# A change to a kernel

A Trainium2 kernel in raw Bass. Each change is traced through the code before it is run; then its result is given, and at the end why.

## The inputs

From the reference program:

~~~python
D_MODEL = 2048
BATCH = 1
SEQ = 512
DEPTH = 1
N_MIXERS = 4
N_SWA = (DEPTH + 3) // N_MIXERS
N_RWKV = (DEPTH + 2) // N_MIXERS
N_MLSTM = (DEPTH + 1) // N_MIXERS
N_FOX = DEPTH // N_MIXERS
SWA_HEAD_DIM = 64
SWA_HEADS = D_MODEL // SWA_HEAD_DIM
SWA_KV_HEADS = SWA_HEADS // 8
SWA_GROUP = SWA_HEADS // SWA_KV_HEADS
SWA_WIDTH = SWA_HEADS * SWA_HEAD_DIM
SWA_KV_WIDTH = SWA_KV_HEADS * SWA_HEAD_DIM
SWA_IN = 2 * SWA_WIDTH + 2 * SWA_KV_WIDTH
SWA_WINDOW = 128
SWA_BLOCK = 128
REL_BUCKETS = 32
REL_MAX_DIST = 128
RWKV_HEAD_DIM = 64
RWKV_HEADS = D_MODEL // RWKV_HEAD_DIM
RWKV_DECAY_LORA = 96
RWKV_AAA_LORA = 96
RWKV_N_MIX = 6
MLSTM_HEADS = 8
MLSTM_V_DIM = D_MODEL // MLSTM_HEADS
MLSTM_QK_DIM = MLSTM_V_DIM // 2
MLSTM_QK_WIDTH = MLSTM_HEADS * MLSTM_QK_DIM
MLSTM_V_WIDTH = MLSTM_HEADS * MLSTM_V_DIM
MLSTM_IN = 2 * MLSTM_QK_WIDTH + 3 * MLSTM_V_WIDTH + 2 * MLSTM_HEADS
MLSTM_CHUNK = 128
FOX_HEAD_DIM = 64
FOX_HEADS = D_MODEL // FOX_HEAD_DIM
FOX_BLOCK = 128
def setup_inputs(seed=0):
    out = dict(first_inputs(seed))
    for name, value in second_inputs(seed + 1).items():
        if name != "x":
            out[name + "_2"] = value
    return out
def setup_inputs(seed=0):
    import zlib
    import numpy as np
    out = dict(_drawn_inputs(seed))
    spreads = {}
    factors = {'swa_norm': 4.499,
     'swa_q_gain': 8.0,
     'swa_k_gain': 8.0,
     'swa_sinks': 8.0,
     'norm_w_2': 3.905,
     'q_norm_w_2': 8.0,
     'k_norm_w_2': 7.46,
     'lambda_q1_2': 4.056,
     'lambda_k1_2': 2.952,
     'subln_w_2': 8.0}
    for name, (base, spread) in spreads.items():
        noise = np.random.default_rng([zlib.crc32(name.encode()), seed]).standard_normal(out[name].shape)
        drawn = base * np.exp(spread * noise) if base else spread * noise
        out[name] = __import__('jax').numpy.asarray(drawn.astype(out[name].dtype))
    for name, factor in factors.items():
        out[name] = (out[name] * factor).astype(out[name].dtype)
    return out
~~~

## The kernel

This version passes the check below. Parts that the changes do not touch are left out, as marked.

~~~python
import math
from contextlib import ExitStack
import numpy as np
import concourse.bass as bass
from concourse import mybir
P = 128
TOK = 512
META = 16
ALL = META + TOK
D = 2048
KC = D // P
NB = TOK // P
QTR = KC // 4
POINTS = 8
HEADS, KV, HD = 32, 4, 64
SWA_K = HEADS * HD
SWA_V = SWA_K + KV * HD
SWA_GATE = SWA_V + KV * HD
UNITS = 4
BUCKETS, MAX_DIST = 32, 128
REL_COLS = 3 * P - 1
REL_PITCH = 4 * P
# ... lines 23 to 39 left out
def shape_constants():
# ... lines 41 to 46 left out
    before = (k < m).astype(f)
# ... lines 48 to 59 left out
    dist = 2 * P - 1 - np.arange(REL_COLS)
# ... lines 61 to 66 left out
    outside = np.broadcast_to(np.where(inside, 0, MASKED).astype(f), (HEADS, REL_COLS))
    return {"c_mats": mats, "c_rope": np.stack([cos, sin]), "c_causal": causal, "c_strict": strict,
            "c_rel": np.stack([onehot, np.ascontiguousarray(outside)])}
def build(nc, x, rel_bias, norm1, w_in1, q_gain1, k_gain1, sinks, w_out1, meta, norm2, w_in2, q_gain2, k_gain2,
          lq1, lk1, lq2, lk2, subln, w_out2, c_mats, c_rope, c_causal, c_strict, c_rel, rel_rows, x1, out):
    with ExitStack() as ctx:
        def sb(name, shape, dt=F32, scope=ctx):
            return scope.enter_context(nc.sbuf_tensor(name, shape, dt))
# ... lines 75 to 84 left out
        ident, head_ones, ones, before = (mats[:, i, :] for i in range(4))
# ... lines 86 to 103 left out
        relw = sb("relw", [BUCKETS, HEADS], scope=rel)
        relc = sb("relc", [BUCKETS, 2, REL_COLS], scope=rel)
        relb = sb("relb", [HEADS, REL_COLS], scope=rel)
        rel.close()
        p1 = sb("p1", [P, 4, 2 * P], scope=one)
        rel_end = sb("rel_end", [P, 160], scope=one)
        sink = sb("sink", [P, 2, HEADS], scope=one)
        sink_u = sb("sink_u", [P, 2, 2, 2], scope=one)
        bias = sb("bias", [P, 2, 2, 2 * P], scope=one)
        kh2 = sb("kh2", [P, KV, TOK], F32R, scope=one)
        kl2 = sb("kl2", [P, KV, TOK], F32R, scope=one)
        v2 = sb("v2", [P, KV, NB, 2, HD], scope=one)
# ... lines 116 to 161 left out
        S = ps("S", [P, 2, TOK])
# ... lines 163 to 176 left out
        rel_mm, rel_ok, rel_out = sem("rel_mm"), sem("rel_ok"), sem("rel_out")
# ... lines 178 to 184 left out
        a_ev = sem("a_ev")
# ... lines 186 to 207 left out
        b_z, b_abs, b_e, b_ln, b_sp, b_lk, b_c, b_a, b_pv, b_zero, b_sum, b_kh, b_kl, b_lh, b_ll, b_out = (
            sem("b_" + n) for n in ("z", "abs", "e", "ln", "sp", "lk", "c", "a", "pv", "zero", "sum", "kh", "kl", "lh", "ll",
                                    "out"))
        exact_ok = sem("exact_ok")
        def after(eng, s, value):
            if not isinstance(value, int) or value > 0:
# ... lines 214 to 219 left out
        x1_v = bass.AP(tensor=x1.tensor, offset=0, ap=[[TOK, P], [P * TOK, KC], [1, TOK]])
        out_v = out.rearrange("(t p) n -> p t n", p=P)
        ds = bass.ds
# ... lines 223 to 226 left out
        DF_PV = {9 + 4 * j: j for j in range(NB)}
        DF_EXP = {2 + 2 * n: n for n in range(2 * NB)}
        DF_W = {5 + 4 * j: j for j in range(NB)}
        DF_PT = {8 + 4 * j: j for j in range(NB)}
        SB_Z = {1 + 4 * n: n for n in range(NB + 1)}
        SB_LK = {2 + 4 * n: n for n in range(NB + 1)}
        SB_C = {5 + 4 * n: n for n in range(NB + 1)}
        SB_SPLIT = {3 + 4 * n: n for n in range(NB + 1)}
        SB_LATER = {7 + 4 * n: n for n in range(NB)}
        SB_A = {6 + 4 * n: n for n in range(NB + 1)}
        SB_PV = {8 + 4 * n: n for n in range(NB + 1)}
        SWA_S = {3: 0, 5: 1, 7: 2, 9: 3}
        SWA_T = {7: 0, 9: 1, 11: 2, 13: 3}
        SWA_PV = {8: 0, 10: 1, 12: 2, 14: 3}
        def sb_tile(n):
            if n < NB:
                t = NB - 1 - n
                return P, META + P * t, P * t
            return META, 0, 0
        block = ctx.enter_context(nc.Block())
        @block.sync
        def _(sp):
            def weights(tile, slot, w_v, col):
                for part, s in enumerate((raw_in[slot], raw_late[slot])):
                    c = slice(part * KC // 2, part * KC // 2 + KC // 2)
                    after(sp, w_lo, 4 * (tile - 2) + 2 * part + 2)
                    sp.dma_start(raw[:, slot, c, :], w_v[:, c, ds(col, P)]).then_inc(s, 16)
            sp.dma_start(mats[:, :, :], c_mats.rearrange("k p m -> p k m")).then_inc(mats_in, 16)
            def x_columns(t):
                sp.dma_start(rows[:, :, TOK * t:TOK * t + TOK], x_v[:, :, TOK * t:TOK * t + TOK]).then_inc(x_in[t], 16)
            def kv_weights(g):
                after(sp, w_lo, 4 * (g - 2) + 4)
                for half, col in enumerate((SWA_K, SWA_V)):
                    sp.dma_start(raw[:, g % 2, :, HD * half:HD * half + HD],
                                 w1_v[:, :, col + HD * g:col + HD * g + HD]).then_inc(raw_in[g % 2], 16)
            x_columns(0)
            kv_weights(0)
            for t in range(1, NB):
# ... lines 265 to 274 stand in the diff
                weights(T_UNIT + 2 * u + 1, 1, w1_v, SWA_GATE + P * (4 * g + i))
            for g in range(KV):
                unit_loads(0, g)
            for i in range(1, UNITS):
                for g in range(KV):
                    unit_loads(i, g)
            def out_loads(first, w_v, residual, store):
                def tile(i, half):
                    c = 2 * i + half
                    weights(first + c, half, w_v, P * c)
                    residual(c, i, half)
                for half in range(2):
                    tile(0, half)
                with sp.Fori(1, KC // 2) as i:
                    for half in range(2):
                        tile(i, half)
                        store(2 * i + half - 2, half)
            def x_tile(c, i, half):
                if isinstance(c, int) and c == 0:
                    sp.wait_ge(a_out, 8 * UNITS)
                after(sp, r_t, c - 1)
                sp.dma_start((chain_sq if half else chain_raw)[:, 0:TOK].rearrange("p (t n) -> p t n", t=NB),
                             x_v[:, :, ds(P * c, P)]).then_inc(r_in[half], 16)
            def x1_store(c, half):
                sp.wait_ge(x1_sum, c + 1)
                sp.dma_start(x1_v[:, ds(c, 1), :].rearrange("p a n -> p (a n)"),
                             mixed[:, ds(c, 1), :].rearrange("p a n -> p (a n)")).then_inc(x1_out, 16)
            def x1_tile(c, i, half):
                if isinstance(c, int) and c == 0:
                    sp.wait_ge(d_out, N2)
                    sp.wait_ge(b_out, N2)
                after(sp, y_raw, c - 1)
                sp.dma_start((chain_sq if half else chain_raw)[:, 0:TOK],
                             x1_v[:, ds(c, 1), :].rearrange("p a n -> p (a n)")).then_inc(y_in[half], 16)
            def out_store(c, half):
                sp.wait_ge(y_sum, c + 1)
                sp.dma_start(out_v[:, :, ds(P * c, P)],
                             (gate_raw if half else gate_e)[:, :].rearrange("p (t n) -> p t n", t=NB)).then_inc(y_out[half], 16)
            def head_load(h, ti):
                weights(T_HEAD + 8 * h + ti, ti % 2, w2_v, TILES2[ti][1] + P * h)
            out_loads(T_OUT1, wo1_v, x_tile, x1_store)
            head_load(0, 0)
            head_load(0, 1)
            for half in range(2):
                x1_store(KC - 2 + half, half)
            for ti in range(2, len(TILES2)):
                if ti != SBQ:
                    head_load(0, ti)
            with sp.Fori(1, N2) as h:
                for ti in range(len(TILES2)):
                    if ti != SBQ:
                        head_load(h, ti)
            sp.wait_ge(x1_out, 16 * KC)
            out_loads(T_OUT2, wo2_v, x1_tile, out_store)
            for half in range(2):
                out_store(KC - 2 + half, half)
            for half in range(2):
                sp.wait_ge(y_out[half], 16 * (KC // 2))
        @block.gpsimd
        def _(pool):
            for col, g in enumerate((q_gain1, k_gain1, q_gain2, k_gain2)):
                for half in range(2):
                    pool.dma_start(gains[HD * half:HD * half + HD, col:col + 1],
                                   g.rearrange("(p a) -> p a", a=1)).then_inc(c_in, 16)
            pool.dma_start(gains[:, 4:5], subln.rearrange("(p a) -> p a", a=1)).then_inc(c_in, 16)
            pool.dma_start(sink[:, 1, :], sinks.rearrange("(a n) -> a n", a=1).broadcast_to([P, HEADS])).then_inc(c_in, 16)
            pool.dma_start(relw[:, :], rel_bias).then_inc(c_in, 16)
            pool.dma_start(relc[:, :, :], c_rel.rearrange("k p m -> p k m")).then_inc(c_in, 16)
            def bias_rows(i, g):
                after(pool, a_neg, 8 * (4 * i + g - 1))
# ... lines 345 to 350 stand in the diff
            def sinks_of(i, g):
                u = 4 * i + g
                after(pool, a_es, 8 * (u - 1))
                pool.tensor_copy(sink_u[:, g % 2, :, :], sink[:, :, ds(8 * g + 2 * i, 2)]).then_inc(sinku_ok, 1)
            for g in range(KV):
                if g:
                    bias_rows(0, g)
                sinks_of(0, g)
            for i in range(1, UNITS):
                for g in range(KV):
                    bias_rows(i, g)
                    sinks_of(i, g)
            pool.wait_ge(a_out, 8 * UNITS)
            pool.dma_start(metar[:, :], meta).then_inc(m_in, 16)
            pool.dma_start(strict, c_strict.rearrange("k p m -> p k m")).then_inc(m_in, 16)
            for n, v in enumerate((lq1, lk1, lq2, lk2)):
                pool.dma_start(lamv[:, n, :], v.rearrange("(a n) -> a n", a=1).broadcast_to([P, HD])).then_inc(m_in, 16)
            pool.dma_start(rope[:, :, :], c_rope.rearrange("k p m -> p k m")).then_inc(c2_in, 16)
            pool.dma_start(causal[:, :], c_causal).then_inc(c2_in, 16)
            def sb_query_weights(h):
                after(pool, w_lo, 4 * (T_HEAD + 8 * h + SBQ - 2) + 4)
                pool.dma_start(raw[:, 0, :, :], w2_v[:, :, ds(P * h, P)]).then_inc(sbq_in, 16)
            sb_query_weights(0)
            with pool.Fori(1, N2) as h:
                sb_query_weights(h)
        @block.tensor
        def _(pe):
            def product(dst, slot, k, cols, last, chunk_done):
                for n, (w, v) in enumerate(((wh, xh), (wh, xl), (wl, xh))):
                    for d, (a, b) in zip(dst, cols):
                        mm = pe.matmul(d, w[:, slot, k, :], v[:, k, a:b], start=(k == 0 and n == 0),
                                       stop=(k == KC - 1 and n == 2))
                if last:
                    mm.then_inc(tile_done, 1)
                elif chunk_done:
                    mm.then_inc(chunk_done, 1)
            def gemm(tile, slot, dst, cols, at_point, chunk_ready=None, chunk_done=None):
                for k in range(KC):
# ... lines 389 to 396 left out
            SPLIT = [(0, ALL // 2), (ALL // 2, ALL)]
            def x_bank(c):
                return S[:, c % 2, :] if c % 4 < 2 else G[:, c % 4, :]
            def x_transpose_in(c):
                if c % 4 == 0:
                    pe.wait_ge(x_in[c // 4], 16)
                if c >= 4:
                    pe.wait_ge(x_lo, c - 3)
                for t in range(NB):
                    mm = pe.transpose(x_bank(c)[:, P * t:P * t + P], rows[:, t, P * c:P * c + P], ident)
                mm.then_inc(t_done, 1)
            def next_chunk(k):
                pe.wait_ge(x_lo, k + 1)
                if k + 4 < KC:
                    x_transpose_in(k + 4)
            pe.wait_ge(mats_in, 16)
            pe.wait_ge(gain_in, 16 * 2)
            pe.transpose(T[:, 0:2 * KC], gain_rows, ident[0:2 * KC, 0:2 * KC]).then_inc(gain_t, 1)
            for c in range(4):
                x_transpose_in(c)
            def first_factors():
                pe.wait_ge(diag_ok, NB)
                for t in range(NB):
                    mm = pe.matmul(O[:, P * t:P * t + P], ones, diag[:, t, :], start=True, stop=True)
                mm.then_inc(rs1_mm, 1)
                pe.wait_ge(c_in, 16 * 12)
                pe.wait_ge(gain_ok, 1)
                pe.matmul(T[0:HEADS, 0:REL_COLS], relw[:, :], relc[:, 0, :], start=True, stop=True).then_inc(rel_mm, 1)
            def kv_stat_of(g):
                pe.wait_ge(kv_raw, g + 1)
                pe.matmul(G[:, g, :], head_ones, chain_sq[:, 0:TOK], start=True, stop=True).then_inc(kv_stat, 1)
            def kv_transpose(g):
                if g:
                    pe.wait_ge(kv_v, g)
                else:
                    pe.wait_ge(rel_ok, 1)
                for t in range(NB):
                    mm = pe.transpose(T[:, P * t:P * t + P], chain_raw[:, P * t:P * t + P], ident)
# ... lines 435 to 445 stand in the diff
                gemm(T_KV + g, g % 2, [G[:, g, :]], PLAIN, at_point, next_chunk if g == 0 else None)
            def swa_stat(u):
                after(pe, q_sq, u + 1)
                after(pe, a_pT, 4 * u)
                for j in range(NB):
                    mm = pe.matmul(G[:, 2, 2 * j:2 * j + 2], chain_sq[:, P * j:P * j + P], head_ones[:, 0:P:HD],
                                   start=True, stop=True)
                mm.then_inc(q_stat, 1)
            def swa_scores(u, g, j):
                a, width = (0, P) if j == 0 else (P * (j - 1), 2 * P)
                if j == 0:
                    after(pe, q_lo, 2 * u + 2)
                    pe.wait_ge(kv_lo, 2 * KV)
                after(pe, a_ev, 4 * u + j - 1)
                for hh in range(2):
                    q_block = qs[:, hh, P * j:P * j + P]
                    dst = S[:, j % 2, 2 * P * hh:2 * P * hh + width]
                    pe.matmul(dst, q_block, kh2[:, g, a:a + width], start=True, stop=False)
                    mm = pe.matmul(dst, q_block, kl2[:, g, a:a + width], start=False, stop=True)
                mm.then_inc(a_s, 1)
            def swa_transpose(u, j):
                after(pe, a_p, 8 * u + 2 * j + 2)
                after(pe, a_pT, 4 * u + j - 1)
                dst = G[:, 2, :] if j % 2 else T[:, :]
                for s in range(1 if j == 0 else 2):
                    for hh in range(2):
                        b = 2 * s + hh
                        mm = pe.transpose(dst[:, P * b:P * b + P], p1[:, 2 * (j % 2) + hh, P * s:P * s + P], ident)
                mm.then_inc(a_t, 1)
            def swa_values(u, g, j):
                after(pe, a_pT, 4 * u + j + 1)
                if j == 0:
                    pe.wait_ge(kv_v, KV)
                    after(pe, a_out, 2 * u - 1)
                elif j == 2:
                    after(pe, a_out, 2 * u)
                dst = (G[:, 3, :] if j >= 2 else O[:, :])[:, 2 * P * (j % 2):2 * P * (j % 2) + 2 * P]
                blocks = [0] if j == 0 else [j - 1, j]
                for s, b in enumerate(blocks):
                    mm = pe.matmul(dst, v2[:, g, b, :, :].rearrange("p a n -> p (a n)"),
                                   pT1[:, j % 2, 2 * P * s:2 * P * s + 2 * P], start=(s == 0),
                                   stop=(s == len(blocks) - 1))
                mm.then_inc(a_pv, 1)
            def swa_step(u, g, m):
                if m == 2:
                    swa_stat(u)
                if m in SWA_T:
                    swa_transpose(u, SWA_T[m])
                if m in SWA_S:
                    swa_scores(u, g, SWA_S[m])
                if m in SWA_PV:
                    swa_values(u, g, SWA_PV[m])
            def swa_window(i, g, attend):
                u, gp = 4 * i + g, window(i, g)[1]
# ... lines 500 to 507 stand in the diff
                after(pe, q_sq, u)
                gemm(T_UNIT + 2 * u, 0, [G[:, 0, :]], PLAIN, query_step)
                if isinstance(u, int) and u == 0:
                    pe.wait_ge(kv_ln, 2)
                after(pe, g_ev, u)
                gemm(T_UNIT + 2 * u + 1, 1, [G[:, 1, :]], PLAIN, lambda p: swa_step(u, g, p))
            for g in range(KV):
                swa_window(0, g, attend=g > 0)
            for i in range(1, UNITS):
                for g in range(KV):
                    swa_window(i, g, attend=True)
            for m in range(8, 16):
                swa_step(4 * UNITS - 1, 3, m)
            def x_transpose(c, half):
                after(pe, r_in[half], 8 * (c - half) + 16)
                after(pe, r_col, c)
                src = chain_sq if half else chain_raw
                for t in range(NB):
                    mm = pe.transpose(T[:, P * t:P * t + P], src[:, P * t:P * t + P], ident)
                mm.then_inc(r_t, 1)
            def meta_transpose():
                pe.wait_ge(meta_rows, 1)
                pe.wait_ge(a_out, 8 * UNITS)
                for c in range(KC):
                    mm = pe.transpose(O[:, META * c:META * c + META], metar[:, P * c:P * c + P], ident[0:META, 0:META])
                mm.then_inc(meta_t, 1)
            def out1_tile(i, half, last=False):
                c = 2 * i + half
                first = isinstance(c, int) and c == 0
                if first:
                    pe.wait_ge(q_lo, 2 * 4 * UNITS)
                    pe.wait_ge(q_sq, 4 * UNITS)
                    pe.wait_ge(g_ev, 4 * UNITS)
                    pe.wait_ge(a_pT, 4 * 4 * UNITS)
                after(pe, x1_sum, c - 1)
                def at_point(p):
                    if p == 4:
                        x_transpose(c, half)
                    if p == 6 and isinstance(c, int) and c == 2:
# ... lines 547 to 564 left out
            def out2_tile(i, half):
                c = 2 * i + half
                first = isinstance(c, int) and c == 0
# ... lines 568 to 696 left out
            def head(h, attend):
                for ti, (name, _, two, with_meta) in enumerate(TILES2):
                    for owner, back in OWNERS2[name]:
                        if owner in ("dfq", "dfk"):
                            after(pe, n_ln, 2 * (h - back) + (1 if owner == "dfq" else 2))
                        elif owner in ("dfg", "sbg"):
# ... lines 703 to 705 left out
                    def at_point(p, ti=ti):
                        if isinstance(h, int) and h == 0 and ti == 0 and p == 6:
# ... lines 708 to 714 left out
                        elif attend:
                            sb_step(h - 1, 8 * ti + p)
                    first = isinstance(h, int) and h == 0 and ti == 0
                    if first:
                        pe.wait_ge(x1_sum, KC - 1)
                    if with_meta and isinstance(h, int) and h == 0 and ti == 1:
# ... lines 721 to 731 left out
        def _(act):
            A = nc.scalar.activation
            KV_LOADS = 2 * 16 * (KV // 2)
# ... lines 735 to 737 left out
            def kv_loaded(g):
                return (raw_in[g % 2], 32 * (g // 2 + 1), "whole") if g < KV else unit_loaded(0, 0)
# ... lines 740 to 763 left out
                act.wait_ge(t_done, c + 1)
                A(xh[:, c, META:ALL], x_bank(c), ACT.Copy, scale=gnorm[:, 0, c:c + 1]).then_inc(x_hi, 1)
            for n, norm in enumerate((norm1, norm2)):
                act.dma_start(gain_rows[KC * n:KC * n + KC, :], norm.rearrange("(c p) -> c p", p=P)).then_inc(gain_in, 16)
            nc.scalar.preload_act_table_set("natural_log_exp_and_others")
            act.wait_ge(sets_ok, 1)
            act.wait_ge(gain_ok, 1)
            for c in range(4):
                x_hi_of(c)
            for quarter in range(4):
                split(0, 0, quarter, kv_loaded(0))
                for c in range(4 + 3 * quarter, 7 + 3 * quarter):
                    x_hi_of(c)
            for quarter in range(4):
                split(0, 1, quarter, kv_loaded(1))
                if quarter < 2:
                    if quarter:
                        act.wait_ge(sq_act, quarter)
                    row_sum(quarter)
            act.wait_ge(sq_act, 2)
            act.wait_ge(sq_dve, 2)
            A(rstd[:, 0, 0:NB], ssq[:, 0, 0:NB], ACT.Ln, bias=eps[:, 0:1], scale=1.0 / D).then_inc(rs_done, 1)
            act.wait_ge(rs_done, 1)
            A(rstd[:, 0, 0:NB], rstd[:, 0, 0:NB], ACT.Exp, scale=-0.5).then_inc(rs_done, 1)
            act.wait_ge(rs1_mm, 1)
            A(rs1[:, :], O[:, :], ACT.Copy).then_inc(rs1_ok, 1)
            def kv_chain(g):
                act.wait_ge(kv_ev, g + 1)
                after(act, kv_t, g)
                A(chain_sq[:, 0:TOK], chain_raw[:, 0:TOK], ACT.Square).then_inc(kv_raw, 1)
            def kv_rstd(g):
                act.wait_ge(kv_stat, g + 1)
                A(chain_rs[:, 0:TOK], G[:, g, :], ACT.Ln, bias=eps[:, 0:1], scale=1.0 / HD).then_inc(kv_ln, 1)
                act.wait_ge(kv_ln, g + 1)
                A(chain_rs[:, 0:TOK], chain_rs[:, 0:TOK], ACT.Exp, scale=-0.5).then_inc(kv_rs, 1)
            def kv_split(g):
                act.wait_ge(kv_n, g + 1)
                for half in range(2):
# ... lines 802 to 815 stand in the diff
                if isinstance(u, int) and u == 0:
                    act.wait_ge(rs1_mm, 1)
                act.wait_ge(kv_stat, KV)
                after(act, q_stat, u)
                A(chain_sq[:, 0:TOK], G[:, 0, :], ACT.Square).then_inc(q_sq, 1)
                for hh in range(2):
                    A(qs[HD * hh:HD * hh + HD, hh, :], G[HD * hh:HD * hh + HD, 0, :], ACT.Copy).then_inc(q_hi, 1)
            def q_rstd(u):
                after(act, q_var, u + 1)
                A(rq[:, 1, :], rq[:, 0, :], ACT.Ln).then_inc(q_ln, 1)
                after(act, q_ln, u + 1)
                after(act, a_ev, 4 * u)
                A(rq[:, 1, :], rq[:, 1, :], ACT.Exp, scale=-0.5).then_inc(q_rs, 1)
            def swa_evict(u, j):
                width = P if j == 0 else 2 * P
                after(act, a_s, 4 * u + j + 1)
                after(act, q_rs, u + 1)
                after(act, a_t, 4 * u + j - 1)
                for hh in range(2):
                    n = 2 * j + hh
                    mm = A(p1[:, 2 * (j % 2) + hh, 0:width], S[:, j % 2, 2 * P * hh:2 * P * hh + width], ACT.Copy,
                           scale=rq[:, 1, n:n + 1])
                mm.then_inc(a_ev, 1)
            def swa_exp(u, g, j):
                width = P if j == 0 else 2 * P
                for hh in range(2):
                    n = 2 * j + hh
                    p = p1[:, 2 * (j % 2) + hh, 0:width]
                    after(act, a_neg, 8 * u + n + 1)
                    A(p, p, ACT.Exp, bias=st1[:, n, 0:1], scale=-1.0, accum_out=st1[:, n, 1:2]).then_inc(a_exp, 1)
                    after(act, sinku_ok, u + 1)
                    A(st1[:, n, 2:3], sink_u[:, g % 2, 1, hh:hh + 1], ACT.Exp, bias=st1[:, n, 0:1]).then_inc(a_es, 1)
            def swa_pT(u, j):
                width = 2 * P if j == 0 else 4 * P
                after(act, a_t, 4 * u + j + 1)
                after(act, a_pv, 4 * u + j - 1)
                A(pT1[:, j % 2, 0:width], (G[:, 2, :] if j % 2 else T[:, :])[:, 0:width], ACT.Copy).then_inc(a_pT, 1)
            def gate_exp(u):
                after(act, g_ev, u + 1)
                after(act, g_ok, u)
                A(gate_e[:, :], gate_in[:, :], ACT.Exp, scale=-1.0).then_inc(g_act, 1)
                after(act, g_act, 3 * u + 1)
                A(gate_e[:, :], gate_e[:, :], ACT.Ln, bias=1.0).then_inc(g_act, 1)
            def gate_sigmoid(u):
                after(act, g_act, 3 * u + 2)
                A(gate_e[:, :], gate_e[:, :], ACT.Exp, scale=-1.0).then_inc(g_act, 1)
            def swa_step(u, g, m):
                if m == 0:
# ... lines 864 to 875 stand in the diff
                    gate_sigmoid(u)
            def swa_window(i, g, attend):
                u = 4 * i + g
# ... lines 879 to 889 stand in the diff
                for m in range(8):
                    swa_step(u, g, m)
                    if m % 2 == 0:
                        split(T_UNIT // 2 + u + 1, 0, m // 2, unit_loaded(u + 1, 0))
            for g in range(KV):
                swa_window(0, g, attend=g > 0)
            for i in range(1, UNITS):
                for g in range(KV):
                    swa_window(i, g, attend=True)
            for m in range(8, 16):
                swa_step(4 * UNITS - 1, 3, m)
            def mixed_hi():
                for c in range(KC):
                    A(xh[:, c, META:ALL], mixed[:, c, :], ACT.Copy).then_inc(split_hi, 1)
            def x_column(c, half):
                after(act, r_t, c + 1)
                after(act, x1_sum, c - 1)
                A((gate_e if half else chain_rs)[:, 0:TOK], T[:, :], ACT.Copy).then_inc(r_col, 1)
            def x1_square(c, half):
                after(act, x1_sum, c + 1)
                after(act, sq_sum, c - 1)
                A((y_col if half else gate_raw)[:, :], mixed[:, ds(c, 1), :].rearrange("p a n -> p (a n)"),
                  ACT.Square).then_inc(sq_col, 1)
            def x1_hi(c):
                act.wait_ge(chunk_free, c + 1) if c < KC - 1 else act.wait_ge(tile_done, T_OUT1 + KC)
                act.wait_ge(x1_sum, c + 1)
                A(xh[:, c, META:ALL], mixed[:, c, :], ACT.Copy, scale=gnorm[:, 1, c:c + 1]).then_inc(x_hi, 1)
            def out1_tile(i, half):
                c = 2 * i + half
                if not (isinstance(c, int) and c == 0):
                    x1_square(c - 1, 1 - half)
                for quarter in range(4):
                    split(T_OUT1 // 2 + i + half, 1 - half, quarter, out_loaded(OUT1_LOADS, i + half, 1 - half))
                x_column(c, half)
            def meta_sums():
                act.wait_ge(m_in, 16 * 6)
                junk = S[0:META, :, :].rearrange("p a b -> p (a b)")
                for half in range(2):
# ... lines 928 to 1082 left out
            def head(h, attend):
                for ti in range(len(TILES2)):
                    for p in range(POINTS):
# ... lines 1086 to 1089 left out
                        elif attend:
# ... lines 1091 to 1093 left out
                        if isinstance(h, int) and h == 0 and ti == 0 and p == 7:
# ... lines 1095 to 1108 left out
            def out2_tile(i, half, last=False):
# ... lines 1110 to 1114 left out
                elif not (isinstance(i, int) and i == 0):
# ... lines 1116 to 1129 left out
        def _(dve):
# ... lines 1131 to 1156 left out
                    x_lo_of(c)
            for quarter in range(4):
                split(0, 1, quarter)
                if quarter < 2:
                    if quarter:
                        dve.wait_ge(sq_dve, quarter)
                    row_sum(2 + quarter)
            dve.wait_ge(rs_done, 2)
            for t in range(NB):
                V.tensor_scalar(diag[:, t, :], ident, rstd[:, 0, t:t + 1], None, ALU.mult).then_inc(diag_ok, 1)
            V.tensor_scalar(row_eps[:, :], ssq[:, 0, 0:NB], EPS / D, EPS * EPS, ALU.mult, ALU.add)
            dve.wait_ge(c_in, 16 * 12)
            V.tensor_tensor(gains[:, 1:2], gains[:, 1:2], gains[:, 0:1], ALU.mult)
            V.tensor_scalar(gains[:, 2:3], gains[:, 2:3], HD ** -0.5, None, ALU.mult)
            V.tensor_scalar(gains[:, 4:5], gains[:, 4:5], 1.0 - LAM_INIT, None, ALU.mult)
            V.tensor_scalar(sink[:, 0, :], sink[:, 1, :], -1.0, None, ALU.mult).then_inc(sink_ok, 1)
            dve.wait_ge(rel_mm, 1)
            V.scalar_tensor_tensor(out=relb[:, :], in0=T[0:HEADS, 0:REL_COLS], scalar=HD ** 0.5, in1=relc[:, 1, :],
                                   op0=ALU.mult, op1=ALU.add).then_inc(rel_ok, 1)
            def kv_evict(g):
                dve.wait_ge(tile_done, g + 1)
                dve.wait_ge(rs1_ok, 1)
                after(dve, kv_t, g)
                after(dve, kv_n, g)
                V.tensor_tensor(chain_raw[:, 0:TOK], G[:, g, :], rs1[:, :], ALU.mult).then_inc(kv_ev, 1)
            def kv_finish(g):
                dve.wait_ge(kv_rs, g + 1)
                if g:
                    dve.wait_ge(kv_lo, 2 * g)
                V.scalar_tensor_tensor(out=qn[0:HD, :], in0=chain_raw[0:HD, 0:TOK], scalar=gains[0:HD, 1:2],
                                       in1=chain_rs[0:HD, 0:TOK], op0=ALU.mult, op1=ALU.mult).then_inc(kv_n, 1)
                dve.wait_ge(kv_t, g + 1)
                V.tensor_copy(v2[:, g, :, :, :], T[:, :].rearrange("p (t a n) -> p t a n", t=NB, a=2)[:, :, 1:2, :]
                              .broadcast_to([P, NB, 2, HD])).then_inc(kv_v, 1)
            def kv_split(g):
                for half in range(2):
                    dve.wait_ge(kv_hi, 2 * g + 1 + half)
                    V.tensor_tensor(kl2[HD * half:HD * half + HD, g, :], qn[0:HD, :], kh2[0:HD, g, :].bitcast(F32),
# ... lines 1195 to 1205 stand in the diff
            def swa_bias(i, u, g, j):
                width = P if j == 0 else 2 * P
                if j == 0:
                    after(dve, bias_in[g % 2], 16 * (2 * i + g // 2 + 1))
                    after(dve, sinku_ok, u + 1)
                after(dve, a_ev, 4 * u + j + 1)
                for hh in range(2):
                    n = 2 * j + hh
                    p = p1[:, 2 * (j % 2) + hh, 0:width]
                    V.tensor_tensor_reduce(p, p, bias[:, g % 2, hh, 2 * P - width:2 * P], -HD ** -0.5,
                                           sink_u[:, g % 2, 0, hh:hh + 1], ALU.add, ALU.min,
                                           st1[:, n, 0:1]).then_inc(a_neg, 1)
            def swa_scale(u, j):
                width = P if j == 0 else 2 * P
                for hh in range(2):
                    n = 2 * j + hh
                    p = p1[:, 2 * (j % 2) + hh, 0:width]
                    after(dve, a_es, 8 * u + n + 1)
                    V.tensor_tensor(st1[:, n, 3:4], st1[:, n, 1:2], st1[:, n, 2:3], ALU.add).then_inc(a_mid, 1)
                    after(dve, a_mid, 16 * u + 2 * n + 1)
                    V.reciprocal(st1[:, n, 4:5], st1[:, n, 3:4]).then_inc(a_mid, 1)
                    after(dve, a_mid, 16 * u + 2 * n + 2)
                    V.tensor_scalar(p, p, st1[:, n, 4:5], None, ALU.mult).then_inc(a_p, 1)
            def swa_out(i, u, g, half):
                after(dve, g_ok, u + 1)
                after(dve, a_pv, 4 * u + 2 * half + 2)
                src = (G[:, 3, :] if half else O[:, :]).rearrange("p (b a n) -> p b a n", b=2, a=2)
                for hh in range(2):
                    lo, hi = HD * hh, HD * hh + HD
                    of = lambda t: t.rearrange("p (b n) -> p b n", b=2)
                    mm = V.tensor_tensor(
                        of(mixed[lo:hi, ds(4 * g + i, 1), 2 * P * half:2 * P * half + 2 * P]
                           .rearrange("p a n -> p (a n)")),
                        src[lo:hi, :, hh:hh + 1, :].rearrange("p b a n -> p b (a n)"),
                        of(sg1[lo:hi, 2 * P * half:2 * P * half + 2 * P]), ALU.mult)
                mm.then_inc(a_out, 1)
            def gate_finish(u):
                after(dve, g_act, 3 * u + 3)
                after(dve, a_out, 2 * u)
                V.tensor_tensor(sg1[:, :], gate_in[:, :], gate_e[:, :], ALU.mult).then_inc(g_ok, 1)
            def gate_evict(u):
                after(dve, tile_done, T_UNIT + 2 * u + 2)
                after(dve, g_ok, u)
                V.tensor_tensor(gate_in[:, :], G[:, 1, :], rs1[:, :], ALU.mult).then_inc(g_ev, 1)
            def swa_step(i, u, g, m):
                if m == 0:
                    for hh in range(2):
                        lo, hi = HD * hh, HD * hh + HD
                        after(dve, q_hi, 2 * u + 1 + hh)
                        V.tensor_tensor(qs[HD - lo:P - lo, hh, :], G[lo:hi, 0, :], qs[lo:hi, hh, :].bitcast(F32),
                                        ALU.subtract).then_inc(q_lo, 1)
                if m == 2:
                    after(dve, q_stat, u + 1)
                    after(dve, q_ln, u)
                    of = lambda t: t.rearrange("p (j h) -> p j h", j=NB)
                    V.scalar_tensor_tensor(out=of(rq[:, 0, :]), in0=of(G[:, 2, 0:2 * NB]), scalar=1.0 / HD,
                                           in1=row_eps[:, :].rearrange("p (j a) -> p j a", a=1).broadcast_to([P, NB, 2]),
                                           op0=ALU.mult, op1=ALU.add).then_inc(q_var, 1)
                if m - 3 in SWA_S:
                    swa_scale(u, SWA_S[m - 3])
                if m - 1 in SWA_S:
                    swa_bias(i, u, g, SWA_S[m - 1])
                if m == 8:
                    gate_evict(u)
                if m == 12:
                    gate_finish(u)
                if m in (13, 15):
                    swa_out(i, u, g, m // 14)
            def swa_window(i, g, attend):
                u = 4 * i + g
                ip, gp = window(i, g)
# ... lines 1277 to 1287 stand in the diff
                for m in range(8):
                    swa_step(i, u, g, m)
                    if m % 2 == 0:
                        split(T_UNIT // 2 + u + 1, 0, m // 2)
            for g in range(KV):
                swa_window(0, g, attend=g > 0)
            for i in range(1, UNITS):
                for g in range(KV):
                    swa_window(i, g, attend=True)
            for m in range(8, 16):
                swa_step(UNITS - 1, 4 * UNITS - 1, 3, m)
            def mixed_lo(base):
                for c in range(KC):
                    dve.wait_ge(split_hi, base + c + 1)
                    V.tensor_tensor(xl[:, c, META:ALL], mixed[:, c, :], xh[:, c, META:ALL].bitcast(F32),
                                    ALU.subtract).then_inc(split_lo, 1)
            def x1_add(c, half):
                after(dve, tile_done, T_OUT1 + c + 1)
                after(dve, r_col, c + 1)
                if isinstance(c, int) and c == 0:
                    dve.wait_ge(split_lo, KC)
                V.tensor_tensor(mixed[:, ds(c, 1), :].rearrange("p a n -> p (a n)"), G[:, half, :],
                                (gate_e if half else chain_rs)[:, 0:TOK], ALU.add).then_inc(x1_sum, 1)
            def x1_squares(c, half):
                after(dve, sq_col, c + 1)
                sq = (y_col if half else gate_raw)[:, :]
                if isinstance(c, int) and c == 0:
                    V.tensor_copy(x1_sq[:, :], sq).then_inc(sq_sum, 1)
                else:
                    dve.wait_ge(sq_sum, c)
                    V.tensor_tensor(x1_sq[:, :], x1_sq[:, :], sq, ALU.add).then_inc(sq_sum, 1)
            def x1_lo(c):
                dve.wait_ge(x_hi, KC + c + 1)
                V.scalar_tensor_tensor(out=xl[:, c, META:ALL], in0=mixed[:, c, :], scalar=gnorm[:, 1, c:c + 1],
                                       in1=xh[:, c, META:ALL].bitcast(F32), op0=ALU.mult,
                                       op1=ALU.subtract).then_inc(x_lo, 1)
            def out1_tile(i, half):
                c = 2 * i + half
                for quarter in range(4):
                    split(T_OUT1 // 2 + i + half, 1 - half, quarter)
                if not (isinstance(c, int) and c == 0):
# ... lines 1329 to 1344 left out
            def meta_columns():
                dve.wait_ge(meta_t, 1)
                meta_cols = later[:, 0:META * KC].rearrange("p (c m) -> p c m", c=KC)
                V.tensor_tensor(meta_cols, O[:, 0:META * KC].rearrange("p (c m) -> p c m", c=KC),
                                gnorm[:, 1, :].rearrange("p (c a) -> p c a", a=1).broadcast_to([P, KC, META]),
# ... lines 1350 to 1516 left out
            def head(h, attend):
                for ti in range(len(TILES2)):
                    for p in range(POINTS):
# ... lines 1520 to 1523 left out
                        elif attend:
# ... lines 1525 to 1527 left out
                    if isinstance(h, int) and h == 0 and ti == 0:
# ... lines 1529 to 1560 left out
def kernel(**inputs):
# ... lines 1562 to 1573 left out
    args.append(nc.dram_tensor("rel_rows", (HEADS * P + 1, REL_PITCH), F32, kind="Internal").ap())
# ... lines 1575 to 1579 left out
~~~

## The check

Each version is built for the chip and then run in the instruction-level simulator with its race detector on. The run must end, and the outputs must be finite and agree with the reference within bounds. A version can fail by a data race, a semaphore race, a deadlock, NaN or inf, wrong values, a read of memory that it has not written, or a refusal by the build. The simulator fills memory that was never written with NaN and refuses most reads of bytes that still belong to an earlier tile. The race detector takes semaphore waits and drains, with what follows from them, as order. Queue order serves between TensorE's matmuls and transposes, except in the row-tile case below; on another engine it does not order a compute instruction's write after an earlier compute instruction's read, whatever the distance. It also counts as data races, when nothing orders them, two engines on one PSUM bank and 32-partition quadrant, reads included; two matmuls from different row tiles of one tiling mode into one bank and quadrant; and two Pool instructions in which different Q7 cores both read or both write the same 16 partitions, the cores being counted from each operand's start partition. A wait on an engine's compute instruction covers its earlier compute instructions. Most reads of SBUF or PSUM bytes last written under another tensor's name are refused, padding included.

## Change 1, to the kernel above

~~~diff
--- before.py
+++ after.py
@@ -265,10 +265,6 @@
                 x_columns(t)
             for g in range(1, KV):
                 kv_weights(g)
-            sp.wait_ge(rel_ok, 1)
-            sp.dma_start(bass.AP(tensor=rel_rows.tensor, offset=0,
-                                 ap=[[P * REL_PITCH, HEADS], [REL_PITCH + 1, P], [1, REL_COLS]]),
-                         relb[:, :].rearrange("h (a n) -> h a n", a=1).broadcast_to([HEADS, P, REL_COLS])).then_inc(rel_out, 16)
             def unit_loads(i, g):
                 u = 4 * i + g
                 weights(T_UNIT + 2 * u, 0, w1_v, P * (4 * g + i))
@@ -345,6 +341,10 @@
                 pool.dma_start(bias[:, g % 2, :, :],
                                rel_rows[ds((8 * g + 2 * i) * P, 2 * P), P - 1:3 * P - 1]
                                .rearrange("(h p) c -> p h c", p=P)).then_inc(bias_in[g % 2], 16)
+            pool.wait_ge(rel_ok, 1)
+            pool.dma_start(bass.AP(tensor=rel_rows.tensor, offset=0,
+                                   ap=[[P * REL_PITCH, HEADS], [REL_PITCH + 1, P], [1, REL_COLS]]),
+                           relb[:, :].rearrange("h (a n) -> h a n", a=1).broadcast_to([HEADS, P, REL_COLS])).then_inc(rel_out, 16)
             pool.wait_ge(rel_out, 16)
             bias_rows(0, 0)
             pool.wait_ge(sink_ok, 1)
@@ -435,11 +435,11 @@
                 mm.then_inc(kv_t, 1)
             for g in range(KV):
                 def at_point(p, g=g):
-                    if g == 1 and p == 1:
+                    if g == 1 and p == 3:
                         first_factors()
-                    if g and p == 3:
+                    if g and p == 5:
                         kv_stat_of(g - 1)
-                    if g and p == 4:
+                    if g and p == 6:
                         kv_transpose(g - 1)
                 if g == 1:
                     pe.wait_ge(x_lo, KC)
@@ -500,8 +500,8 @@
                 def query_step(p):
                     if attend:
                         swa_step(u - 1, gp, 8 + p)
-                    elif p in (3, 4):
-                        (kv_stat_of if p == 3 else kv_transpose)(KV - 1)
+                    elif p in (5, 6):
+                        (kv_stat_of if p == 5 else kv_transpose)(KV - 1)
                 if isinstance(u, int) and u < 2:
                     pe.wait_ge(kv_ln, u + 1)
                 after(pe, q_lo, 2 * u)
@@ -802,14 +802,14 @@
                     A(kh2[HD * half:HD * half + HD, g, :], qn[0:HD, :], ACT.Copy).then_inc(kv_hi, 1)
             for g in range(1, KV):
                 for m in range(POINTS):
-                    if m == 1:
+                    if m == 4:
                         kv_chain(g - 1)
-                    if m == 4:
+                    if m == 6:
                         kv_rstd(g - 1)
-                    if m == 6:
-                        kv_split(g - 1)
                     if m % 2 == 0:
                         split((g + 1) // 2, (g + 1) % 2, m // 2, kv_loaded(g + 1))
+                    if m == 7:
+                        kv_split(g - 1)
             def q_split(u):
                 after(act, tile_done, T_UNIT + 2 * u + 1)
                 after(act, a_s, 4 * u)
@@ -864,12 +864,12 @@
                     q_split(u)
                 if m == 2:
                     q_rstd(u)
+                if m in SWA_T:
+                    swa_pT(u, SWA_T[m])
                 if m in SWA_S:
                     swa_evict(u, SWA_S[m])
                 if m - 2 in SWA_S:
                     swa_exp(u, g, SWA_S[m - 2])
-                if m in SWA_T:
-                    swa_pT(u, SWA_T[m])
                 if m == 9:
                     gate_exp(u)
                 if m == 11:
@@ -879,11 +879,11 @@
                 for m in range(8):
                     if attend:
                         swa_step(u - 1, window(i, g)[1], 8 + m)
-                    elif m == 1:
+                    elif m == 4:
                         kv_chain(KV - 1)
-                    elif m == 4:
+                    elif m == 6:
                         kv_rstd(KV - 1)
-                    elif m == 6:
+                    elif m == 7:
                         kv_split(KV - 1)
                     if m % 2 == 0:
                         split(T_UNIT // 2 + u, 1, m // 2, unit_loaded(u, 1))
@@ -1195,11 +1195,10 @@
                                     ALU.subtract).then_inc(kv_lo, 1)
             for g in range(1, KV):
                 for m in range(POINTS):
-                    if m == 0:
+                    if m == 3:
                         kv_evict(g - 1)
-                    if m == 5:
+                    if m == 7:
                         kv_finish(g - 1)
-                    if m == 7:
                         kv_split(g - 1)
                     if m % 2 == 0:
                         split((g + 1) // 2, (g + 1) % 2, m // 2)
@@ -1277,11 +1276,10 @@
                 for m in range(8):
                     if attend:
                         swa_step(ip, u - 1, gp, 8 + m)
-                    elif m == 0:
+                    elif m == 3:
                         kv_evict(KV - 1)
-                    elif m == 5:
+                    elif m == 7:
                         kv_finish(KV - 1)
-                    elif m == 7:
                         kv_split(KV - 1)
                     if m % 2 == 0:
                         split(T_UNIT // 2 + u, 1, m // 2)
~~~

### Trace

1. Hunks in the diff's order.
 - SP: the DMA `relb` -> `rel_rows` (`rel_ok` wait, `rel_out` increment) leaves the SP queue.
 - Pool: the same wait and DMA enter before `pool.wait_ge(rel_out, 16)`.
 - PE kv tiles: `first_factors` p 1->3, `kv_stat_of` 3->5, `kv_transpose` 4->6 (O, T, G, `kv_stat`, `kv_t`).
 - PE unit 0: the same for `KV - 1`, points 5 and 6.
 - ACT kv loop: chain m 1->4, rstd 4->6, split of `kh2` 6->7, now after the weight split.
 - ACT `swa_step`: `swa_pT` moves before `swa_evict` and `swa_exp`.
 - ACT unit 0: m 4, 6, 7.
 - DVE kv loop and unit 0: `kv_evict` 0->3, `kv_finish` 5->7.

2. Rel DMA: operand and count. `relb` is [32, 383] fp32, written by DVE with `.then_inc(rel_ok, 1)`. Pool waits `rel_ok` >= 1, so the source is written. Destination rows start at 128*512*h + 513*p and run 383 elements, so no element is named twice. A plain fp32 copy from GpSimd is legal by the Trainium skill's DMA page. `rel_out` reaches 16 once, and only Pool waits on it in the printed lines. `bias_rows(0, 0)` therefore reads landed data. Can Pool stall in a cycle? `rel_ok` needs `rel_mm`, from PE in kv tile 1, which needs `c_in`; those loads were issued earlier by Pool. No cycle.

3. Rel DMA: lifetime of the source. `relw`, `relc`, `relb` are in scope `rel`; `rel.close()` precedes `p1` and `rel_end`. Bytes per partition: relw 128, relc 2*383*4 = 3064, relb 1532. Unpadded, relb spans about 3192 to 4724. `p1` is 4*256*4 = 4096 bytes and `rel_end` 640, together 4736, just the padded size of the three. So `p1[:, 3, :]` (3072 to 4096) lies on the first 900 or so bytes of relb, on partitions 0 to 31 as well. The DMA must have read relb before anyone writes `p1[:, 3, :]`.

4. First write there: `swa_evict(0, 1)`, hh = 1, at ACT m = 5: `A(p1[:, 2 * (j % 2) + hh, 0:width], ...)` with index 3, width 256. Its waits are `a_s` >= 2, `q_rs` >= 1, and `a_t` >= 0, which is empty.
 - `a_s` 2 is PE's `swa_scores(0, 0, 1)`. PE has waited `q_lo` 2, `kv_lo` 8, and `a_ev` 0 (empty).
 - `q_rs` comes from `q_var`, DVE m = 2.
 - DVE's first wait on `bias_in`, which would carry `rel_out`, is `swa_bias(0, 0, 0, 0)` at m = 4. Its `a_neg` reaches ACT only in `swa_exp(0, 0, 0)`, which stands after `swa_evict(0, 1)` in the same step m = 5. The `sinku_ok` wait also stands there.
 - PE's first need of `a_p`, which would carry `a_neg`, is `swa_transpose(0, 0)` at m = 7.
 So no printed Pool semaphore covers the `rel_out` completion before the write.

5. What ordered it before? The DMA stood on SP ahead of every `unit_loads`. ACT splits wait `unit_loaded(0, 0)`, `unit_loaded(0, 1)` and `unit_loaded(1, 0)`, each on `raw_in` filled by later DMAs of the same SP queue. "A wait on an engine's compute instruction covers its earlier compute instructions" gives the link if it extends to a queue's DMAs. The Trainium skill's DMA page gives part of it: descriptors on one ring start in order, and a later completion implies the earlier one has finished reading, per SDMA engine. Either way the link runs through the SP queue. After the change the reader is on the Pool queue, and ACT awaits nothing later on that queue before m = 5.

6. Could an indirect path exist? SP's weight waits are on `w_lo`. DVE's split of tile T_UNIT+2 quarter 2 follows `swa_bias(.., 0)` at m = 4, but it releases loads of T_UNIT+4, which ACT awaits only in window 1. PE at m = 5 is in the gate tile of unit 0, split in the earlier loop. `c_in` was issued before the rel DMA. The bodies of ACT's `split` and of `gemm` are left out; nothing printed closes the gap.

7. Evict j = 0 writes p1 indices 0 and 1, width 128: bytes 0 to 512 and 1024 to 1536, over relw and relc. Their readers are PE (`rel_mm`) and DVE (`rel_ok`). ACT reaches them through `a_s`, since PE waited `rel_ok` in `kv_transpose(0)`. Closed.

8. kv schedule, g = 1. DVE m = 3 `kv_evict(0)` needs `tile_done` 1 and `rs1_ok`; ACT produced the latter after `rs1_mm`, PE p = 3 of tile 1. ACT m = 4 chain needs `kv_ev` 1; PE p = 5 needs `kv_raw` 1; ACT m = 6 needs `kv_stat` 1; PE p = 6 needs `rel_ok`, given before DVE's loop. DVE m = 7 needs `kv_rs` 1 and `kv_t` 1; ACT m = 7 split needs `kv_n` 1, and DVE's `kv_split` needs `kv_hi` 1 and 2. DVE's m = 6 weight split precedes `kv_finish`, and ACT's m = 6 split precedes its m = 7. No cycle.

9. Reuse, g = 2. `kv_evict(1)` waits `kv_t` 1 and `kv_n` 1, covering chain_raw. `kv_chain(1)` waits `kv_t` 1, which follows PE's read of chain_sq. T is rewritten after `kv_v` 1, qn after `kv_lo` 2. The last trip, group 3 in unit 0: PE points 5 and 6, DVE `kv_split(3)` at m = 7, then PE's `kv_lo` 8 wait at step m = 3 in the gate tile. Banks: `kv_ln` u+1 guards G0; `kv_ln` 2 guards G1; `swa_stat` on G2 follows `q_sq`, after ACT's read in `kv_rstd(2)`. Closed.

10. `swa_pT` first. At m = 7 `swa_pT(0, 0)` needs `a_t` 1: PE transposes before scores in its step, and needs `a_p` 2 from DVE m = 6, fed by ACT `swa_exp(0)` at m = 5. At m = 9 `swa_pT(1)` needs `swa_exp(1)`, issued at m = 7. At m = 13 `swa_pT(3)` needs `swa_exp(3)`, m = 11. Its `a_pv` waits, 4u+j-1, are met by values two steps back. No cycle and no stale operand.

11. Weighing. The schedule hunks close. The riskiest access is the Pool-queue DMA's read of `relb` against ACT's write of `p1[:, 3, :]` in `swa_evict(0, 1)`: different queue, no completion wait between. The reservation is that hidden lines of `split` or `gemm` might carry an order. The forecast is a data race in SBUF.

Verdict before the run: it fails with a data race (chance of passing: 30 in 100).

### Result

The version failed with a data race.

~~~text
RaceCondition: Single-core race (core 0)
WRITE(p1) without proper synchronization with prior op READ(relb) that updates rel_out to 16, but this WRITE only waited on rel_out >= 0. The prior op is SDMA packets on SWDGE queue 0 (qPoolDynamic) engines 0,1,2,3,4,5,6,7,8,9,10,11,12,13,14,15 (#12 on engine 0).
Prior Instruction I-585 :  PL DMACopy wait:S[rel_ok]>=1 out=[dt.float32@rel_rows_set:[[65536, 32], [513, 128], [1, 383]]] in=[dt.float32@relb_set:[[383, 32], [0, 128], [1, 383]]] queue=qPoolDynamic mode=Copy oob_is_err=True cce_op=AluOpType.bypass single_packet=False ant_dge_precooked=False  update:S[rel_out]+=16
Current Instruction I-6456 : ACT Activation out=[dt.float32@p1_set+768:[[1024, 128], [1, 256]]] in=[dt.float32@S_set+768:[[1024, 128], [1, 256]], 0, dt.float32@rq_set+11:[[16, 128], [1, 1]], 0] func=ActivationFunctionType.Copy  update:S[a_ev]++1
~~~

## Trying a fix

Step 4 found this fault: p1_set+768 is index 3, written by swa_evict(0, 1) as I-6456, while I-585 on qPoolDynamic may still read relb. ACT holds rel_out >= 0; the repair needs 16 there.

~~~diff
--- before.py
+++ after.py
@@ -832,4 +832,6 @@
                 after(act, q_rs, u + 1)
                 after(act, a_t, 4 * u + j - 1)
+                if isinstance(u, int) and u == 0 and j == 1:
+                    act.wait_ge(rel_out, 16)
                 for hh in range(2):
                     n = 2 * j + hh
~~~

The full count of 16 puts every packet's read of relb before the first write of index 3; later writers on those bytes follow that ACT write. Indices 0 to 2 end at byte 3072, below relb. No cycle appears: Pool's DMA needs rel_ok, which DVE gives before its kv loop. The remaining risk is a second fault in the rescheduled points or in left-out lines, which the first one hid. Chance of passing: 86 in 100.

The patched version passed the check.

The run confirms that the wait ends the race and that no second fault appears in the simulator; the patched version was not run on a chip. The patch cures the fault at the first write of `p1[:, 3, :]` and keeps every hunk. It gives up overlap of that write with the DMA. A wait ahead of ACT's first `swa_window` would also serve, but holds more work. The forecast's "later writers on those bytes follow that ACT write" rests partly on left-out lines.

## Why change 1 failed

The check's rule decides: on different engines and queues semaphore waits and drains, with what follows from them, order a write after an earlier read. Before the change the DMA stood on SP ahead of `unit_loads`, whose loads ACT's splits await. Within one ring a later packet's write comes after an earlier packet's read, likely the order the detector accepted. A chip is exposed too; corrupted bias rows there are possible, not run.

The trace in hindsight. The forecast was right. Step 4 decided it, with step 3 giving the shared bytes. Step 10's words that the `a_pv` waits "are met by values two steps back" hold only when counted in blocks, since `4u+j-1` is reached by the product of block 4u+j-2. Counted in steps of m they are false: for j = 2 the transpose copy is at m = 11 and needs the product of m = 8, and for j = 3 it is m = 13 against m = 10, so three steps; for j = 0 and 1 they reach the previous unit, and in unit 0 they are empty. Its conclusion stands. Steps 5 and 6 rested partly on the left-out bodies of `split` and `gemm`; the result settles that no hidden line orders the pair. The patched version passes with the schedule hunks in place, which supports steps 8 to 10, though no run tested a hunk alone.

To carry over. When a DMA moves to another issuing queue, check who later overwrites its source bytes, including tensors allocated after a scope closes, and whether that writer's order came only from later DMAs on the old queue.
